# A change to a kernel

A Trainium2 kernel in raw Bass. Each change is traced through the code before it is run; then its result is given, and at the end why.

## The inputs

From the reference program:

~~~python
D_MODEL = 1024
BATCH = 1
SEQ = 256
DEPTH = 2
HEAD_DIM = 64
N_SB_HEADS = 12
SB_WIDTH = N_SB_HEADS * HEAD_DIM
N_MEM_HEADS = 4
MEM_WIDTH = N_MEM_HEADS * HEAD_DIM
MEM_TOKENS = 256
MIX_WIDTH = SB_WIDTH + MEM_WIDTH
POOL_WINDOWS = (2, 4, 8, 16)
N_POOL_GROUPS = len(POOL_WINDOWS)
POOL_WIDTH = SB_WIDTH
POOL_GROUP = POOL_WIDTH // N_POOL_GROUPS
D_FF = -(-8 * D_MODEL // (3 * 256)) * 256
SB_BLOCK = 128
N_A_LAYERS = DEPTH // 2
N_B_LAYERS = DEPTH - N_A_LAYERS
EPS = 1e-6
DEPTH_2 = 1
N_HEADS_A = 8
N_IDX_HEADS = 8
IDX_DIM = 32
TOPK_TOKENS = 256
N_HEADS_B = 8
N_KV_GROUPS_B = 2
HEADS_PER_GROUP = N_HEADS_B // N_KV_GROUPS_B
CMP_BLOCK = 32
CMP_STRIDE = 16
CMP_HIDDEN = 128
SLC_BLOCK = 64
N_SLC_BLOCKS = 16
WINDOW = 512
FORCED_SCORE = 1.0e4
N_BUCKETS = 32
MAX_DISTANCE = 128
D_FF_2 = 4 * D_MODEL
Q_BLOCK_A = 128
Q_BLOCK_B = 64
W_QA = N_HEADS_A * HEAD_DIM
W_KA = HEAD_DIM
W_VA = HEAD_DIM
W_QI = N_IDX_HEADS * IDX_DIM
W_KI = IDX_DIM
W_WI = N_IDX_HEADS
def setup_inputs(seed=0):
    out = dict(first_inputs(seed))
    for name, value in second_inputs(seed + 1).items():
        if name != "x":
            out[name + "_2"] = value
    return out
def setup_inputs(seed=0):
    import zlib
    import numpy as np
    out = dict(_drawn_inputs(seed))
    spreads = {}
    factors = {'mem_norm': 8.0,
     'kv_norm': 2.841,
     'b_norm_mix': 4.897,
     'norm_mix_2': 3.283,
     'cmp_pe_k_2': 8.0,
     'cmp_pe_v_2': 3.078,
     'norm_mlp_2': 3.141,
     'norm_final_2': 2.727}
    for name, (base, spread) in spreads.items():
        noise = np.random.default_rng([zlib.crc32(name.encode()), seed]).standard_normal(out[name].shape)
        drawn = base * np.exp(spread * noise) if base else spread * noise
        out[name] = __import__('jax').numpy.asarray(drawn.astype(out[name].dtype))
    for name, factor in factors.items():
        out[name] = (out[name] * factor).astype(out[name].dtype)
    return out
~~~

## The kernel

This version passes the check below. Parts that the changes do not touch are left out, as marked.

~~~python
from contextlib import ExitStack
import numpy as np
import concourse.bass as bass
from concourse import mybir
S = 256
D = 1024
P = 128
KC = D // P
FF1 = 2816
FF2 = 4096
SB = 768
HD = 64
# ... lines 13 to 21 left out
JOBS = [("in", 4, 2, "act"), ("mem_a", 2, 1, "act"), ("mem_b", 2, 1, "act"), ("a_out", 4, 2, "dve"),
        ("a_gu", 22, 11, "dve"), ("a_down", 11, 2, "dve"), ("kv", 6, 3, "act"), ("q", 4, 2, "act"),
# ... lines 24 to 37 left out
GAMMAS = ["mem_norm", "a_norm_mix", "a_norm_ffn", "kv_norm", "b_norm_mix", "b_norm_ffn", "norm_mix_2",
          "norm_mlp_2", "final_norm"]
GCOL = {n: 8 * i for i, n in enumerate(GAMMAS)}
NGROW = 8 * len(GAMMAS) + SB // P
NORMS = ["a_mix", "mem", "a_ffn", "b_mix", "b_ffn", "final1", "mix2", "mlp2", "final2"]
NORM = {n: i for i, n in enumerate(NORMS)}
SET = {n: i for i, n in enumerate(["a_mix", "mem", "a_ffn", "b_mix", "b_ffn", "mix2", "branches", "mlp2"])}
HALF = {n: i for i, n in enumerate(["a_out", "a_down", "q", "b_out", "b_down", "branch_a", "out2", "down2"])}
A0 = {"mem_a": 0, "mem_b": 4, "nsa": 8, "dsa": 24}
O0 = {"mem_a": 0, "sb": 2, "mem_b": 8, "nsa": 10, "dsa": 14}
def build(nc, A):
# ... lines 49 to 51 left out
    with ctx:
        def sem(name):
            return ctx.enter_context(nc.semaphore(name))
# ... lines 55 to 65 left out
        a_hi = place("a_hi", KC * S, f32r)
        a_lo = place("a_lo", KC * S, f32r)
        m_hi = place("m_hi", KC * S, f32r)
        m_lo = place("m_lo", KC * S, f32r)
        ident = place("ident", P)
        ident_r = place("ident_r", P, f32r)
        gam = place("gam", NGROW + 2)
# ... lines 73 to 105 left out
        poolM = over("poolM", 2 * 4 * S)
        wgrp = over("wgrp", 8 * 192)
        stage = over("stage", 512 + 16)
        gamrow = over("gamrow", P)
        relb = over("relb", 16)
        onehot = over("onehot", 512)
        memPA = over("memPA", 4 * 512)
        cur["at"] = r1
        kvB = over("kvB", 2 * 2 * SB)
        qB = over("qB", 2 * D)
        qTB = over("qTB", 8 * S)
        kTB = over("kTB", 6 * S)
        mkTB = over("mkTB", 512)
        sbE = over("sbE", 2 * 2 * 384)
        sbL = over("sbL", 2 * 2 * 384)
        sbW = over("sbW", 2 * 2 * 384)
        sb_neg_r = place("sb_neg_r", 384, f32r, at=cur["at"])
        cur["at"] += 384
        memPB = over("memPB", 4 * 512)
        cur["at"] = r1
        strip = over("strip", 16 * 384)
        front = over("front", 2 * W_FRONT)
        TT = over("TT", 16 * S)
        prob = over("prob", 2 * 2 * 384)
        ps = ctx.enter_context(nc.psum_tensor("ps", [P, 8, 512], fp32))
        L0, TB, OB = 4, 6, 2
        s_raw = [sem(f"raw_loaded{i}") for i in range(NRAW)]
        s_xl, s_inl, s_inh, s_ino = sem("x_left_loaded"), sem("first_half_loaded"), sem("first_parts_hi"), sem("first_parts_lo")
        s_hi, s_lo, s_mm = sem("hi_split"), sem("lo_split"), sem("unit_multiplied")
        s_gact, s_gdve = sem("groups_emptied_act"), sem("groups_emptied_dve")
        s_x, s_mem, s_cst, s_pin, s_out = (sem(n) for n in ("x_loaded", "mem_loaded", "consts_loaded",
                                                                  "pool_loaded", "out_stored"))
# ... lines 138 to 143 stand in the diff
        s_pool, s_poolc, s_grp = sem("pooled"), sem("pooled_copied"), sem("grouped")
        s_ghi, s_glo = sem("grouped_hi"), sem("grouped_lo")
        s_qk, s_qkc = sem("qk_transposed"), sem("qk_copied")
        s_lg, s_m, s_e, s_p = sem("logits"), sem("row_max"), sem("exps"), sem("probs")
        s_pt, s_ptc, s_pv = sem("probs_transposed"), sem("probsT_copied"), sem("values_mixed")
        s_ohi, s_olo = sem("pair_hi"), sem("pair_lo")
        s_z, s_abs, s_sbe, s_sbl, s_tri, s_wt, s_sbpv = (sem(n) for n in ("sb_scores", "sb_negated", "sb_log1p",
            "sb_softplus", "sb_summed", "sb_weights", "sb_mixed"))
        s_neg, s_qkd, s_ptd = sem("sb_mask_rounded"), sem("qk_copied_dve"), sem("probsT_copied_dve")
        s_sg, s_hb, s_ht, s_hhi, s_hlo = (sem(n) for n in ("gate_act", "hidden", "hidden_transposed",
                                                         "hidden_hi", "hidden_lo"))
        s_x2p, s_x2h, s_x2, s_gel, s_cmpp, s_cmpc = (sem(n) for n in ("cmp_tokens", "cmp_hi", "cmp_lo",
            "cmp_gelu", "cmp_kv", "cmp_kv_copied"))
        s_uarg, s_tanh = sem("gelu_arg"), sem("gelu_tanh")
        s_clg, s_clm, s_cex, s_cp, s_cpt, s_cptc = (sem(n) for n in ("cmp_logits", "cmp_shifted", "cmp_exps",
            "cmp_probs", "cmp_probsT", "cmp_probsT_copied"))
        s_gb, s_ix, s_rl, s_ac = (sem(n) for n in ("head_gates", "index_products", "index_relu",
                                                       "index_summed"))
        s_mx = sem("branches_mixed")
        s_sel = sem("selection_ready")
        s_idr = sem("identity_rounded")
        s_fin, s_fin1, s_fin2 = sem("final_rows"), sem("last_rows_dve"), sem("last_rows_act")
        s_last, s_xadd, s_xg = sem("last_products"), sem("last_added"), sem("last_times_gamma")
        s_ind = sem("cmp_inputs_loaded")
        s_gm = sem("gated_product")
        s_stk, s_acc, s_hid = sem("stack_ready"), sem("cmp_products_copied"), sem("cmp_hidden")
        s_wi, s_gbe, s_cau = sem("index_weights"), sem("head_gate_exps"), sem("index_masked")
        s_peT, s_pec, s_x2t = sem("embeddings_transposed"), sem("embeddings_copied"), sem("cmp_tokens_transposed")
        def tok(t, cols, T):
            return t[:, T * cols:(T + 1) * cols]
        def ch(t, c, n=1):
            return t[:, c * S:(c + n) * S]
        def chT(t, c, T):
            return t[:, c * S + T * P:c * S + (T + 1) * P]
        def bank(b, lo=0, hi=512):
            return ps[:, b, lo:hi]
        def both(t, cols, lo, n=512):
# ... lines 181 to 207 left out
        def x2(n, z=None):
            v = m_hi[:, 966 * n:966 * n + 960].rearrange("p (j z c) -> p j z c", j=16, z=2)
# ... lines 210 to 230 left out
        def _(sp):
# ... lines 232 to 270 left out
            for name in ("a_down", "kv", "q", "b_out"):
# ... lines 272 to 293 left out
        def _(pool):
# ... lines 295 to 303 left out
            for n, kv in enumerate(("k", "v")):
                pool.dma_start(per[16 * n:16 * n + 16, :], A[f"cmp_pe_{kv}_2"].rearrange("(j r) d -> j (r d)", r=2))\
                    .then_inc(s_ind, 16)
                pool.dma_start(w2[:, HD * n:HD * n + HD], A[f"cmp_w2_{kv}_2"]).then_inc(s_ind, 16)
# ... lines 308 to 310 left out
        def _(act):
            A_ = nc.scalar.activation
# ... lines 313 to 317 left out
            def split_hi(us, i=0, n=UNIT):
# ... lines 319 to 321 left out
                A_(ring(w_hi, us)[:, 0:n], ring(raw, us)[:, 0:n], ACT.Copy).then_inc(s_hi, 1)
# ... lines 323 to 325 left out
            def squares(name, src, nb):
                for T in range(2):
                    ins = A_(tok(xn, D, T)[:, 512 * nb:512 * nb + 512], tok(src, D, T)[:, 512 * nb:512 * nb + 512],
                             ACT.Square, scale=D ** -0.5, accum_out=ssq[:, 2 * nb + T:2 * nb + T + 1])
                if nb:
                    ins.then_inc(s_ssq, 1)
            def transposed_hi(k, dsts, banks):
                for r in banks:
                    act.wait_ge(s_tp, 4 * k + r + 1)
                    for j in range(2):
                        for g, hi in dsts:
                            c = 2 * r + j
                            src = bank(4 + r, S * j, S * j + S)
                            if g is None:
                                ins = A_(ch(hi, c), src, ACT.Copy)
                            else:
                                ins = A_(ch(hi, c), src, ACT.Copy, scale=gam[:, g + c:g + c + 1])
                    ins.then_inc(s_nhi, 1)
            def enter_norm(norm, prev, set_, dsts, following):
                split_hi(U0[following])
                split_hi(U0[following] + 1)
                transposed_hi(SET[set_], dsts, (0, 1))
                act.wait_ge(s_gdve, emptied(G0[prev], "dve"))
                squares(norm, x_sb, 0)
                transposed_hi(SET[set_], dsts, (2, 3))
                split_hi(U0[following] + 2)
                act.wait_ge(s_gdve, emptied(G0[prev] + 1, "dve"))
                squares(norm, x_sb, 1)
            def mem_exps(stage, h):
                act.wait_ge(s_m, A0[stage] + h + 1)
                for T in range(2):
                    ins = A_(mem_probs(stage, h, S * T, S * T + S), bank(MEM_L[stage][h // 2] + h % 2, S * T, S * T + S), ACT.Exp,
                             bias=m_max[h][:, T:T + 1], accum_out=m_sum[h][:, T:T + 1])
                ins.then_inc(s_e, 1)
            def mem_copy(stage, p):
                act.wait_ge(s_pt, A0[stage] + 2 * p + 1)
                A_(mem_probsT(2 * p), bank(MEM_T[stage][p]), ACT.Copy).then_inc(s_ptc, 1)
            def mem_hi(stage, p):
                pair_hi((O0[stage] + p, 6 + p), s_pv, A0[stage] + 2 * p + 2, a_hi if stage == "mem_a" else m_hi)
            def pair_hi(end, sem_, val, into=m_hi):
                o, c = end
                act.wait_ge(sem_, val)
                A_(ch(into, c), bank(out_bank(o), 0, S), ACT.Copy).then_inc(s_ohi, 1)
            act.wait_ge(s_cst, 32)
            A_(ident_r[:, :], ident[:, :], ACT.Copy).then_inc(s_idr, 1)
            act.wait_ge(s_gamT, 1)
            A_(gam[:, 0:NGROW], bank(0, 0, NGROW), ACT.Copy).then_inc(s_gam, 1)
# ... lines 373 to 379 left out
            def empty_group(g, view, norm, func=ACT.Copy, hi=512):
                act.wait_ge(s_rst, NORM["mix2" if norm == "front" else norm] + 1)
                for T in range(2):
                    ins = A_(view[:, T], bank(2 * PAIR[g] + T, 0, hi), func, scale=rst[norm][:, T:T + 1])
                ins.then_inc(s_gact, 1)
            k_x, k_m = SET["a_mix"], SET["mem"]
            to_a, to_m = [(GCOL["a_norm_mix"], a_hi)], [(GCOL["mem_norm"], m_hi)]
            def part_hi(n):
# ... lines 388 to 390 left out
                A_(w_hi[:, v], raw[:, v], ACT.Copy).then_inc(s_hi if n == 3 else s_inh, 1)
# ... lines 392 to 423 left out
            for r in range(4):
                act.wait_ge(s_pool, r + 1)
                A_(poolT[0:96, 512 * r:512 * r + 512], ps[0:96, 4 + r, :], ACT.Copy).then_inc(s_poolc, 1)
            def grouped_hi(c):
                act.wait_ge(s_grp, c + 1)
                g = 8 * len(GAMMAS) + c
                A_(ch(a_hi, c), bank(c % 2, 0, S), ACT.Copy, scale=gam[:, g:g + 1]).then_inc(s_ghi, 1)
            def q_copy(k, dst, b, scale):
                act.wait_ge(s_qk, k + 1)
                A_(dst, bank(b), ACT.Copy, scale=scale).then_inc(s_qkc, 1)
# ... lines 434 to 437 left out
            A_(stage[0:16, 0:512], ps[0:16, 6, 0:512], ACT.Copy).then_inc(s_tab, 1)
# ... lines 439 to 456 left out
            def gated_act(name, done, norm):
                def body(bs, i, last=False, final=False, entry=False):
                    b_of = bs + 2 * i
                    if not last:
                        for q in range(1 if entry else 0, 1 if final else 2):
                            split_hi(U0[name] + 2 * bs + 2 + q, i)
                        if entry:
                            act.wait_ge(s_rst, NORM[norm] + 1)
                        act.wait_ge(s_mm, U0[name] + 2 * bs + 2 + 4 * i)
                        if not isinstance(b_of, int) or b_of >= 2:
                            act.wait_ge(s_gdve, emptied(G0[name] - 1, "dve") + b_of - 1)
                        for T in range(2):
                            g0 = 1024 * (bs % 2) + 256 * T
                            ins = A_(mlp_a[:, g0:g0 + 256], bank(2 * PAIR[G0[name] + bs] + T, 0, 256), ACT.Sigmoid,
                                     scale=rst[norm][:, T:T + 1])
                        ins.then_inc(s_sg, 1)
                        if final:
                            split_hi(U0[name] + 2 * bs + 3)
                    if last or not isinstance(b_of, int) or b_of >= 1:
                        b = bs - 1
                        act.wait_ge(s_ht, done + b + 1 + 2 * i)
                        A_(h_hi[:, bass.ds(512 * b + 1024 * i, 512)], bank(4 + b % 2), ACT.Copy).then_inc(s_hhi, 1)
                body(0, 0, entry=True)
                with act.Fori(0, 4) as i:
                    body(1, i)
                    body(2, i)
                body(9, 0)
                body(10, 0, final=True)
                body(11, 0, last=True)
            enter_norm("a_ffn", "a_out", "a_ffn", [(GCOL["a_norm_ffn"], a_hi)], "a_gu")
            act.wait_ge(s_tabd, 16)
            act.preload_act_table(ACT.Sigmoid)
            gated_act("a_gu", 0, "a_ffn")
# ... lines 490 to 496 stand in the diff
                if b < 2:
                    split_hi(U0["kv"] + 2 * b + 3)
                act.wait_ge(s_mm, U0["kv"] + 2 * b + 2)
                empty_group(G0["kv"] + b, both(kvB, 2 * SB, 512 * b), "b_mix")
            split_hi(U0["q"] + 1)
            rest("q", 4)
            for r in range(4):
                t, c = B_ROUNDS[r]
                q_copy(2 + r, ch({"k": kTB, "m": mkTB}[t], c, 2), 4 + r, 1.0)
            split_hi(U0["b_out"])
            split_hi(U0["b_out"] + 1)
            act.wait_ge(s_half, HALF["q"] + 1)
            empty_group(G0["q"], both(qB, D, 0), "b_mix")
            act.preload_act_table_set("natural_log_exp_and_others")
            act.wait_ge(s_sbc, 16)
            A_(sb_neg_r[:, :], sb_neg, ACT.Copy).then_inc(s_neg, 1)
            q_copy(6, ch(qTB, 0, 2), 4, HD ** -0.5)
            act.wait_ge(s_mm, U0["q"] + 4)
            empty_group(G0["q"] + 1, both(qB, D, 512), "b_mix")
            def sb_softplus(p):
                powered = []
                for e in range(2):
                    act.wait_ge(s_abs, 2 * p + e + 1)
                    v = sb_half(sbE, p, e)
                    chain[0] += 1
                    A_(v, v, ACT.Exp).then_inc(s_act, 1)
                    powered.append(chain[0])
                for e in range(2):
                    act.wait_ge(s_act, powered[e])
                    v = sb_half(sbE, p, e)
                    A_(v, v, ACT.Ln, bias=1.0).then_inc(s_sbe, 1)
            def sb_weights(p):
# ... lines 529 to 531 left out
                A_(sbW[:, 768 * (p % 2):768 * (p % 2) + 768].rearrange("p (z n) -> p z n", z=2),
# ... lines 533 to 553 left out
            enter_norm("b_ffn", "b_out", "b_ffn", [(GCOL["b_norm_ffn"], a_hi)], "b_gu")
# ... lines 555 to 557 left out
            enter_norm("final1", "b_down", "mix2", [(GCOL["norm_mix_2"], a_hi)], "front")
# ... lines 559 to 566 left out
            def index_relu(h):
# ... lines 568 to 570 left out
                A_(pt[:, 512 * (h % 2):512 * (h % 2) + 384], bank(INDEX_BANK[h % 3], 0, 384), ACT.Relu).then_inc(s_rl, 1)
            def cmp_copy(n):
                act.wait_ge(s_mm, U0[("cmp_k", "cmp_v")[n]] + 1)
                A_(acc[:, 256 * n:256 * n + 256], ps[0:60, 7, 256 * n:256 * n + 256], ACT.Copy).then_inc(s_acc, 1)
            def x2_hi(n):
                act.wait_ge(s_x2p, n + 1)
                A_(x2(n, 0), x2_tokens(n), ACT.Copy).then_inc(s_x2h, 1)
# ... lines 578 to 584 left out
            A_(peT, bank(4, 0, 32), ACT.Copy).then_inc(s_pec, 1)
# ... lines 586 to 590 left out
            q_copy(10, ch(TT, 8, 2), 4, 1.0)
            q_copy(11, ch(TT, 10, 2), 5, 1.0)
# ... lines 593 to 602 left out
            A_(gb.rearrange("p (t n) -> p t n", t=2), both(front, W_FRONT, C_GB, 24), ACT.Exp, scale=-1.0)\
# ... lines 604 to 607 left out
            A_(gth, ga2, ACT.Exp, scale=-2.0).then_inc(s_tanh, 1)
# ... lines 609 to 611 left out
            q_copy(12, ch(TT, 4, 2), 5, HD ** -0.5)
            q_copy(13, ch(TT, 6, 2), 6, HD ** -0.5)
            act.wait_ge(s_cmpp, 1)
            A_(kcmpT, bank(7, 0, 30), ACT.Copy)
            A_(vcmp, bank(7, 128, 256), ACT.Copy).then_inc(s_cmpc, 1)
            split_hi(U0["gates"] + 1)
            q_copy(14, ch(TT, 12, 2), 4, 1.0)
            front_block("front_a", 0, U0["front_a"] + 2, 0)
            q_copy(15, ch(TT, 14, 2), 7, 1.0)
            act.wait_ge(s_clm, 1)
            A_(pc_v, pc_v, ACT.Exp).then_inc(s_cex, 1)
# ... lines 623 to 627 left out
            for p in range(n + 3):
                if 2 <= p < n + 2:
                    act.wait_ge(s_pv, a0 + 2 * p - 6)
                    for e in range(2):
                        act.wait_ge(s_pt, a0 + 2 * p - 3 + e)
                        A_(probT_of(p - 2, e), bank(TB + e, 0, 384), ACT.Copy).then_inc(s_ptc, 1)
                if p < n:
                    for e in range(2):
                        a = a0 + 2 * p + e
                        act.wait_ge(s_m, a + 1)
                        for T, (lo, hi) in enumerate(CAUSAL):
                            v = prob_of(p, e, lo, hi)
                            ins = A_(v, v, ACT.Exp, bias=nmax[e][:, T:T + 1], scale=-1.0,
                                     accum_out=rsum[e][:, T:T + 1])
                        ins.then_inc(s_e, 1)
                if p == 0:
                    q_copy(16, ch(TT, 0, 2), 6, HD ** -0.5)
                if p == 1:
                    q_copy(17, ch(TT, 2, 2), 7, HD ** -0.5)
                    act.wait_ge(s_cpt, 1)
                    A_(pct[:, :], bank(6), ACT.Copy).then_inc(s_cptc, 1)
# ... lines 649 to 655 left out
            for n in (1, 0):
                v = both(gates, 2 * D, D * n, D)
                A_(v, v, ACT.Sigmoid).then_inc(s_sig, 1)
            presplit("branch_a")
            split_hi(U0["out2"])
            transposed_hi(SET["branches"], [(None, a_hi)], (0, 1))
            split_hi(U0["out2"] + 1)
            transposed_hi(SET["branches"], [(None, a_hi)], (2, 3))
            rest("out2", 4)
            enter_norm("mlp2", "out2", "mlp2", [(GCOL["norm_mlp_2"], a_hi)], "up2")
            def up2(bs, i, last=False, final=False, entry=False):
                b_of = bs + 2 * i
                if not last:
# ... lines 669 to 675 left out
                    for T in range(2):
                        r0 = 1024 * (bs % 2) + 512 * T
                        ins = A_(mlp_a[:, r0:r0 + 512], bank(2 * PAIR[G0["up2"] + bs] + T), ACT.Relu,
                                 scale=rst["mlp2"][:, T:T + 1])
# ... lines 680 to 682 left out
                if last or not isinstance(b_of, int) or b_of >= 1:
                    b = bs - 1
                    act.wait_ge(s_ht, 22 + b + 1 + 2 * i)
                    A_(h_hi[:, bass.ds(1024 * b + 2048 * i, 1024)],
                       ps[:, 4 + 2 * (b % 2):6 + 2 * (b % 2), :].rearrange("p z n -> p (z n)"), ACT.Copy)\
# ... lines 688 to 697 left out
            def last_squares(T):
                for nb in range(2):
                    act.wait_ge(s_xadd, 2 * T + nb + 1)
                    ins = A_(tok(kvm, D, T)[:, 512 * nb:512 * nb + 512], tok(x_sb, D, T)[:, 512 * nb:512 * nb + 512],
                             ACT.Square, scale=D ** -0.5, accum_out=ssq[:, 2 * nb + T:2 * nb + T + 1])
                ins.then_inc(s_ssq, 1)
            def last_rows(T):
# ... lines 705 to 707 left out
                A_(v, v, ACT.Copy, scale=rst["final2"][:, T:T + 1]).then_inc(s_fin2, 1)
# ... lines 709 to 713 left out
        def _(dve):
# ... lines 715 to 720 left out
            def split_lo(us, i=0, n=UNIT):
                dve.wait_ge(s_hi, us + 1 + 4 * i)
                V.tensor_tensor(ring(w_lo, us)[:, 0:n], ring(raw, us)[:, 0:n],
                                ring(w_hi, us)[:, 0:n].bitcast(fp32), ALU.subtract).then_inc(s_lo, 1)
# ... lines 725 to 730 left out
            def inverse_rms(name, tile=None):
# ... lines 732 to 735 left out
                link(V.tensor_scalar(y.bitcast(i32), v.bitcast(i32), -0.5, float(0x5F3759DF), ALU.mult, ALU.add))
                link(V.scalar_tensor_tensor(g, v, -0.5, y, ALU.mult, ALU.mult))
                for step in range(3):
                    link(V.tensor_tensor(e, g, y, ALU.mult))
                    ins = V.scalar_tensor_tensor(y, e, 1.5, y, ALU.add, ALU.mult)
                    if step < 2:
                        ins.then_inc(s_dve, 1)
                        chain[0] += 1
                        link(V.scalar_tensor_tensor(g, e, 1.5, g, ALU.add, ALU.mult))
                return ins
            def transposed_lo(k, dsts, banks):
                for r in banks:
                    dve.wait_ge(s_nhi, 4 * k + r + 1)
                    for j in range(2):
                        for g, hi, lo in dsts:
                            c = 2 * r + j
                            src, h = bank(4 + r, S * j, S * j + S), ch(hi, c).bitcast(fp32)
                            if g is None:
                                ins = V.tensor_tensor(ch(lo, c), src, h, ALU.subtract)
                            else:
                                ins = V.scalar_tensor_tensor(ch(lo, c), src, gam[:, g + c:g + c + 1], h,
                                                             ALU.mult, ALU.subtract)
                    ins.then_inc(s_nlo, 1)
# ... lines 759 to 767 left out
            def enter_norm(norm, prev, units, set_, dsts, following):
                split_lo(U0[following])
                add_to_x(prev, units, 0)
                transposed_lo(SET[set_], dsts, (0,))
                add_to_x(prev, units, 1)
                transposed_lo(SET[set_], dsts, (1,))
                split_lo(U0[following] + 1)
                transposed_lo(SET[set_], dsts, (2, 3))
                split_lo(U0[following] + 2)
                inverse_rms(norm).then_inc(s_rst, 1)
            def pair_lo(end, hi=m_hi, lo=m_lo):
                o, c = end
                dve.wait_ge(s_ohi, o + 1)
                V.tensor_tensor(ch(lo, c), bank(out_bank(o), 0, S), ch(hi, c).bitcast(fp32),
                                ALU.subtract).then_inc(s_olo, 1)
# ... lines 783 to 790 left out
            def mem_norm(stage, h):
                dve.wait_ge(s_e, A0[stage] + h + 1)
                link(V.reciprocal(m_rec[h], m_sum[h]))
                for T in range(2):
                    v = mem_probs(stage, h, S * T, S * T + S)
                    ins = V.tensor_scalar(v, v, m_rec[h][:, T:T + 1], None, ALU.mult)
# ... lines 797 to 800 left out
            def mem_lo(stage, p):
                pair_lo((O0[stage] + p, 6 + p), *((a_hi, a_lo) if stage == "mem_a" else (m_hi, m_lo)))
# ... lines 803 to 809 left out
            g1, g2 = GCOL["norm_mix_2"], GCOL["final_norm"]
            V.tensor_tensor(gam[:, g1:g1 + 8], gam[:, g1:g1 + 8], gam[:, g2:g2 + 8], ALU.mult).then_inc(s_dve, 1)
            chain[0] += 1
            k_x, k_m = SET["a_mix"], SET["mem"]
            to_a, to_m = [(GCOL["a_norm_mix"], a_hi, a_lo)], [(GCOL["mem_norm"], m_hi, m_lo)]
            def part_lo(n):
                dve.wait_ge(*((s_hi, 1) if n == 3 else (s_inh, n + 1)))
                v = slice(FIRST_PARTS[n], FIRST_PARTS[n] + 512)
                V.tensor_tensor(w_lo[:, v], raw[:, v], w_hi[:, v].bitcast(fp32), ALU.subtract)\
# ... lines 819 to 839 left out
            def grouped_lo(c):
                dve.wait_ge(s_ghi, c + 1)
                g = 8 * len(GAMMAS) + c
                V.scalar_tensor_tensor(ch(a_lo, c), bank(c % 2, 0, S), gam[:, g:g + 1], ch(a_hi, c).bitcast(fp32),
                                       ALU.mult, ALU.subtract).then_inc(s_glo, 1)
# ... lines 845 to 863 left out
            def gated_dve(name, done, norm):
                def body(bs, i, last=False, final=False, entry=False):
                    b_of = bs + 2 * i
                    if not last:
                        for q in range(1 if entry else 0, 1 if final else 2):
                            split_lo(U0[name] + 2 * bs + 2 + q, i)
                        dve.wait_ge(s_sg, done + b_of + 1)
                        q = PAIR[G0[name] + bs]
                        g, h = (t[:, 1024 * (bs % 2):1024 * (bs % 2) + 512] for t in (mlp_a, mlp_b))
                        def times(dst, lo, sem_):
                            for T in range(2):
                                ins = V.scalar_tensor_tensor(dst[:, 256 * T:256 * T + 256], bank(2 * q + T, lo, lo + 256),
                                                             rst[norm][:, T:T + 1], g[:, 256 * T:256 * T + 256],
                                                             ALU.mult, ALU.mult)
                            ins.then_inc(sem_, 1)
                        times(g, 0, s_gm)
                        dve.wait_ge(s_gm, done + b_of + 1)
                        if not isinstance(b_of, int) or b_of >= 2:
                            dve.wait_ge(s_ht, done + b_of - 1)
                        times(h, 256, s_gdve)
                        if final:
                            split_lo(U0[name] + 2 * bs + 3)
                    if last or not isinstance(b_of, int) or b_of >= 1:
                        b = bs - 1
                        dve.wait_ge(s_hhi, done + b + 1 + 2 * i)
                        cols = bass.ds(512 * b + 1024 * i, 512)
                        V.tensor_tensor(h_lo[:, cols], bank(4 + b % 2), h_hi[:, cols].bitcast(fp32), ALU.subtract)\
                            .then_inc(s_hlo, 1)
                body(0, 0, entry=True)
                with dve.Fori(0, 4) as i:
                    body(1, i)
                    body(2, i)
                body(9, 0)
                body(10, 0, final=True)
                body(11, 0, last=True)
            enter_norm("a_ffn", "a_out", 4, "a_ffn", [(GCOL["a_norm_ffn"], a_hi, a_lo)], "a_gu")
# ... lines 900 to 907 stand in the diff
            rest("q", 4)
            presplit("b_out")
            def q_copy(k, dst, b):
                dve.wait_ge(s_qk, k + 1)
                V.tensor_scalar(dst, bank(b), HD ** -0.5, None, ALU.mult).then_inc(s_qkd, 1)
            def sb_negated(p):
                for e in range(2):
                    dve.wait_ge(s_z, 2 * p + e + 1)
                    z = bank(SB_BANK[p % 3] + e, 0, 384)
                    if p >= 2:
                        dve.wait_ge(s_sbl, 2 * p - 3 + e)
                    V.tensor_scalar(sb_half(sbE, p, e).bitcast(i32), z.bitcast(i32), -2 ** 31, None, ALU.bitwise_or)                        .then_inc(s_abs, 1)
            def sb_plus(p):
                for e in range(2):
                    dve.wait_ge(s_sbe, 2 * p + e + 1)
                    if p >= 2:
                        dve.wait_ge(s_tri, 2 * p - 3 + e)
                    V.scalar_tensor_tensor(sb_half(sbL, p, e), bank(SB_BANK[p % 3] + e, 0, 384), 0.0,
                                           sb_half(sbE, p, e), ALU.max, ALU.add).then_inc(s_sbl, 1)
            def sb_lo(p):
                pair_lo((O0["sb"] + p, p))
            q_copy(7, ch(qTB, 2, 2), 5)
            sb_negated(0)
            sb_negated(1)
            sb_plus(0)
            q_copy(8, ch(qTB, 4, 2), 4)
            q_copy(9, ch(qTB, 6, 2), 5)
            for p in range(5):
                sb_plus(p + 1)
                if p + 2 < 6:
                    sb_negated(p + 2)
                else:
# ... lines 940 to 956 left out
            enter_norm("b_ffn", "b_out", 4, "b_ffn", [(GCOL["b_norm_ffn"], a_hi, a_lo)], "b_gu")
            gated_dve("b_gu", 11, "b_ffn")
            rest("b_down", 11)
            def final_rows(name, dst, load_no, sem_):
                dve.wait_ge(s_gfin, 16 * load_no)
                for T in range(2):
                    ins = V.scalar_tensor_tensor(tok(dst, D, T), tok(x_sb, D, T), rst[name][:, T:T + 1], gfin[:, :],
                                                 ALU.mult, ALU.mult)
                    if load_no == 2 or T:
                        ins.then_inc(s_fin, 1)
            enter_norm("final1", "b_down", 11, "mix2", [(GCOL["norm_mix_2"], a_hi, a_lo)], "front")
            dve.wait_ge(s_rst, NORM["final1"] + 1)
            dve.wait_ge(s_tp, 4 * SET["mix2"] + 4)
# ... lines 970 to 972 left out
            V.tensor_tensor(rst["front"], rst["mix2"], rst["final1"], ALU.mult).then_inc(s_rst, 1)
# ... lines 974 to 988 left out
            def x2_lo(n):
                dve.wait_ge(s_x2h, n + 1)
                V.tensor_tensor(x2(n, 1), x2_tokens(n), x2(n, 0).bitcast(fp32), ALU.subtract).then_inc(s_x2, 1)
# ... lines 992 to 999 left out
            V.tensor_scalar(wi.rearrange("p (t n) -> p t n", t=2), both(front, W_FRONT, C_WI, 8), (8 * 32) ** -0.5, None,
                            ALU.mult).then_inc(s_wi, 1)
            split_lo(U0["front_a"])
            def index_sum(h):
                dve.wait_ge(s_rl, h + 1)
                dve.wait_ge(*((s_ac, h) if h else (s_wi, 1)))
                for T, (lo, hi) in enumerate(CAUSAL):
# ... lines 1007 to 1009 left out
                    if h == 0:
                        ins = V.tensor_scalar(s_, r, w, None, ALU.mult)
                    else:
                        ins = V.scalar_tensor_tensor(s_, r, w, s_, ALU.mult, ALU.add)
# ... lines 1014 to 1024 left out
            link(V.tensor_tensor(ga2, ga1, ga1, ALU.mult))
            link(V.tensor_scalar(ga2, ga2, 0.044715, 1.0, ALU.mult, ALU.add))
            link(V.tensor_tensor(ga2, ga2, ga1, ALU.mult))
            V.tensor_scalar(ga2, ga2, float(np.sqrt(2.0 / np.pi)), -40.0, ALU.mult, ALU.max).then_inc(s_uarg, 1)
# ... lines 1029 to 1033 left out
            V.tensor_tensor(gel, gth, ga1, ALU.mult).then_inc(s_gel, 1)
# ... lines 1035 to 1073 left out
            V.tensor_tensor(pc_v, pc_v, per_row(cmx), ALU.subtract).then_inc(s_clm, 1)
# ... lines 1075 to 1081 left out
            link(V.tensor_tensor(crec.rearrange("p (t n) -> p t n", t=2), crec.rearrange("p (t n) -> p t n", t=2),
                                 gb.rearrange("p (t n) -> p t n", t=2)[:, :, 0:8], ALU.mult))
            V.tensor_tensor(pc_v, pc_v, per_row(crec), ALU.mult).then_inc(s_cp, 1)
            for p in range(n + 3):
# ... lines 1086 to 1106 left out
                if p < n:
# ... lines 1108 to 1111 left out
                    for e in range(2):
                        dve.wait_ge(s_dve, inverted[e])
                        for T, (lo, hi) in enumerate(CAUSAL):
                            v, r = prob_of(p, e, lo, hi), rrec[e][:, T:T + 1]
                            if u["gate"] is None:
                                ins = V.tensor_scalar(v, v, r, None, ALU.mult)
                            else:
                                g = 24 * T + u["gate"] + e
                                ins = V.tensor_scalar(v, v, r, gb[:, g:g + 1], ALU.mult, ALU.mult)
# ... lines 1121 to 1125 left out
                if p == max(TOP_STEPS):
                    dve.wait_ge(s_dve, replaced)
                    V.tensor_scalar(sel[:, 0:384], sc[:, 0:384], TAKEN, NEG, ALU.not_equal, ALU.mult).then_inc(s_sel, 1)
# ... lines 1129 to 1132 left out
            for nb in range(2):
                v = gv[:, :, D + 512 * nb:D + 512 * nb + 512]
                V.tensor_tensor(v, v, pair_banks(PAIR[G0["branch_b"] + nb]), ALU.mult).then_inc(s_gdve, 1)
# ... lines 1136 to 1138 left out
            for nb in range(2):
# ... lines 1140 to 1142 left out
                V.tensor_tensor(va, va, pair_banks(PAIR[G0["branch_a"] + nb]), ALU.mult).then_inc(s_gdve, 1)
# ... lines 1144 to 1147 left out
                transposed_lo(SET["branches"], [(None, a_hi, a_lo)], (2 * nb, 2 * nb + 1))
            rest("out2", 4)
            enter_norm("mlp2", "out2", 4, "mlp2", [(GCOL["norm_mlp_2"], a_hi, a_lo)], "up2")
            def up2(bs, i, last=False, final=False, entry=False):
                b_of = bs + 2 * i
                if not last:
# ... lines 1154 to 1159 left out
                    V.tensor_tensor(mlp_b[:, 1024 * (bs % 2):1024 * (bs % 2) + 1024], r, r, ALU.mult)\
# ... lines 1161 to 1163 left out
                if last or not isinstance(b_of, int) or b_of >= 1:
# ... lines 1165 to 1167 left out
                    V.tensor_tensor(h_lo[:, cols], ps[:, 4 + 2 * (b % 2):6 + 2 * (b % 2), :].rearrange("p z n -> p (z n)"),
                                    h_hi[:, cols].bitcast(fp32), ALU.subtract).then_inc(s_hlo, 1)
# ... lines 1170 to 1183 left out
            def last_gamma(T, nb):
                dve.wait_ge(s_xadd, 2 * T + nb + 1)
                cols = slice(512 * nb, 512 * nb + 512)
                V.tensor_tensor(tok(xn, D, T)[:, cols], tok(x_sb, D, T)[:, cols], gfin[:, cols], ALU.mult)\
                    .then_inc(s_xg, 1)
            def last_rows(T):
# ... lines 1190 to 1192 left out
                V.tensor_scalar(v, v, rst["final2"][:, T:T + 1], None, ALU.mult).then_inc(s_fin1, 1)
# ... lines 1194 to 1199 left out
        def _(pe):
            MM = nc.tensor.matmul
            def group_free(g):
                before = [h for h in range(g) if PAIR[h] == PAIR[g]]
                if before:
                    e = EMPTIED_BY[before[-1]]
                    pe.wait_ge(s_gact if e == "act" else s_gdve, emptied(before[-1], e))
            def mult_pieces(us, pieces, parts, first, last, before=None, need=None):
                wp = [ring(t, us) for t in (w_hi, w_lo)]
                for n, (c, b, wd, off) in enumerate(pieces):
                    if before and n in before:
                        before[n]()
                    if need:
                        need(c)
# ... lines 1214 to 1218 left out
            def block_unit(us, i, q, g, parts, wd=512, nk=4, before=None, need=None):
                pe.wait_ge(s_lo, us + 1 + 4 * i)
                mult_pieces(us, [(nk * q + k, 2 * PAIR[g], wd, wd * k) for k in range(nk)], parts, 0, KC - 1,
                            before, need).then_inc(s_mm, 1)
            def wide_job(name, n, parts, c0=0, before=None, need=None, tail=None, between=None,
# ... lines 1224 to 1226 left out
                def columns(j, nb, ks=(0, 1)):
                    return mult_pieces(U0[name] + j, [(c0 + 2 * j + k, 2 * PAIR[g + nb], 512, D * k + 512 * nb)
                                                      for k in ks], parts, *lim, need=need)
# ... lines 1230 to 1251 left out
                for j in range(first_j, last_j):
# ... lines 1253 to 1257 left out
                    calls = dict(before.get(j, {})) if before else {}
# ... lines 1259 to 1268 left out
                    else:
                        mult_pieces(us, pieces, parts, *lim, before=calls, need=need)\
# ... lines 1271 to 1297 left out
            def block_job(name, n, parts, before=None, need=None):
                for b in range(n):
                    group_free(G0[name] + b)
                    for q in range(2):
                        block_unit(U0[name] + 2 * b + q, 0, q, G0[name] + b, parts,
                                   before=before if b + q == 0 else None, need=need if b == 0 else None)
            def normed(set_):
                seen = set()
                def need(c):
                    if c // 2 not in seen:
                        seen.add(c // 2)
                        pe.wait_ge(s_nlo, 4 * SET[set_] + c // 2 + 1)
                return need
# ... lines 1311 to 1323 left out
            MH, AH, HH = (m_hi, m_lo), (a_hi, a_lo), (h_hi, h_lo)
# ... lines 1325 to 1330 left out
            def mem_flip(r):
                def call():
                    pe.wait_ge(s_mem, 16)
                    pe.wait_ge(s_nlo, 4 * SET["a_mix"] + r + 1)
                    flips(lambda T: tok(memx, D, T), (r,))
                return call
            wide_job("in", 4, AH, before={r: {3: mem_flip(r)} for r in range(4)}, need=normed("a_mix"),
                     in_parts=True)
            block_job("mem_a", 1, MH, need=normed("mem"))
# ... lines 1340 to 1349 left out
            def memory_piece(n):
# ... lines 1351 to 1355 left out
                ins = mult_pieces(us, [(n, 2 * PAIR[G0["mem_b"]], 512, 512 * (n % 4))], MH, 0, KC - 1)
# ... lines 1357 to 1450 left out
            wide_job("a_out", 4, AH, need=mixed_a, tail=x_flips("a_out", 0))
            def gated_pe(name, done, set_, prev):
                need = normed(set_)
                def mult(bs, i):
# ... lines 1455 to 1460 left out
                    for q in range(2):
                        block_unit(U0[name] + 2 * bs + q, i, q, G0[name] + bs, AH,
                                   before={2: x_flips(prev, 1)} if start and q == 0 else None,
                                   need=need if start else None)
                def flip(bs, i, bound=False):
                    b_of = bs + 2 * i
                    pe.wait_ge(s_gdve, emptied(G0[name] - 1, "dve") + b_of + 1)
                    if not isinstance(b_of, int) or b_of >= 2 or done:
                        if not (isinstance(b_of, int) and done + b_of < 2):
                            pe.wait_ge(s_hlo, done + b_of - 1)
                    h = mlp_b[:, 1024 * (bs % 2):1024 * (bs % 2) + 512]
                    for c in range(2):
                        for T in range(2):
                            ins = nc.tensor.transpose(bank(4 + bs % 2, S * c + P * T, S * c + P * T + P),
                                                      h[:, 256 * T + P * c:256 * T + P * c + P], ident[:, :])
                    ins.then_inc(s_ht, 1)
                mult(0, 0)
                mult(1, 0)
                flip(0, 0)
                with pe.Fori(0, 4) as i:
                    mult(2, i)
                    flip(1, i)
                    mult(3, i)
                    flip(2, i)
                mult(10, 0)
                flip(9, 0)
                return lambda: flip(10, 0)
            a_last_flip = gated_pe("a_gu", 0, "a_ffn", "a_out")
            def hidden(done):
                return lambda c: pe.wait_ge(s_hlo, done + c // 2 + 1)
            wide_job("a_down", 11, HH, need=hidden(0), between=a_last_flip, tail=x_flips("a_down", 0))
            block_job("kv", 3, AH, before={2: x_flips("a_down", 1)}, need=normed("b_mix"))
            srcs = {"q": lambda c, T: tok(qB, D, T)[:, P * c:P * c + P],
                    "k": lambda c, T: tok(kvB, 2 * SB, T)[:, P * c:P * c + P], "m": mem_keys(1)}
# ... lines 1495 to 1500 stand in the diff
            keys_in, q_left = emptied(G0["kv"] + 1, "act"), emptied(G0["q"], "act")
            def first_queries():
# ... lines 1503 to 1509 stand in the diff
                if p >= 3:
                    pe.wait_ge(s_wt, p - 2)
                banks = [SB_BANK[p % 3] + e for e in range(2)]
                for e in range(2):
                    MM(bank(banks[e], 0, 384), ident_r[:, :], sb_neg_r[:, :], start=True, stop=False,
                       skip_group_check=True)
                for e in range(2):
                    r = slice(64 * e, 64 * e + 64)
                    MM(bank(banks[e], 0, 256), kTB[r, c:c + P], qTB[r, c:c + S], start=False, stop=False,
                       skip_group_check=True)
                for e in range(2):
                    r = slice(64 * e, 64 * e + 64)
                    MM(bank(banks[e], 256, 384), kTB[r, c + P:c + S], qTB[r, c + P:c + S], start=False, stop=False,
                       skip_group_check=True).then_inc(s_z, 1)
            def sb_sums(p):
                for e in range(2):
                    b = SB_BANK[p % 3] + e
                    pe.wait_ge(s_sbl, 2 * p + e + 1)
                    MM(bank(b, 0, 256), sb_tri, sb_half(sbL, p, e, 0, 256), start=False, stop=False,
                       skip_group_check=True)
                    MM(bank(b, 128, 256), sb_ones, sb_half(sbL, p, e, 256, 384), start=False, stop=False,
                       skip_group_check=True)
                    MM(bank(b, 256, 384), sb_tri, sb_half(sbL, p, e, 256, 384), start=False, stop=True,
                       skip_group_check=True).then_inc(s_tri, 1)
            def sb_values(p):
                o = O0["sb"] + p
                pe.wait_ge(s_wt, p + 1)
                pe.wait_ge(s_olo, o - 1)
                outs = [ps[64 * e:64 * e + 64, OB + o % 2, 0:S] for e in range(2)]
                for e in range(2):
                    v0 = SB + HD * (2 * p + e)
                    MM(outs[e], tok(kvB, 2 * SB, 0)[:, v0:v0 + HD], sb_half(sbW, p, e, 0, 256), start=True, stop=False)
# ... lines 1542 to 1552 left out
            b_round(6, q_left + 1)()
            b_round(7, q_left + 1)()
# ... lines 1555 to 1573 left out
            wide_job("b_out", 4, MH, tail=x_flips("b_out", 0))
            b_last_flip = gated_pe("b_gu", 11, "b_ffn", "b_out")
            wide_job("b_down", 11, HH, need=hidden(11), between=b_last_flip, tail=x_flips("b_down", 0))
# ... lines 1577 to 1590 left out
            def cmp_products(n):
# ... lines 1592 to 1596 left out
                for j in range(16):
                    at = 966 * n + 60 * j
                    ins = MM(ps[0:66, 7, 256 * n:256 * n + 256].rearrange("p (z n) -> p z n", z=2), m_hi[:, at:at + 66],
# ... lines 1600 to 1661 left out
            def front_a_piece(n):
# ... lines 1663 to 1667 left out
                ins = mult_pieces(us, [(n, 2 * PAIR[g], 512, 512 * (n % 4))], AH, 0, KC - 1)
                if n % 4 == 3:
                    ins.then_inc(s_mm, 1)
            def gate_piece(n):
# ... lines 1672 to 1677 left out
                ins = mult_pieces(us, [(4 * (u % 2) + k, 2 * PAIR[g], 512, 512 * k)], AH, 0, KC - 1)
                if k == 3:
                    ins.then_inc(s_mm, 1)
            for b in range(3):
                group_free(G0["front"] + b)
                for q in range(2):
                    block_unit(U0["front"] + 2 * b + q, 0, q, G0["front"] + b, AH,
                               before={(0, 0): {2: x_flips("b_down", 1)}, (2, 0): {2: cmp_flips}}.get((b, q)),
                               need=normed("mix2") if b == 0 else None)
            cmp_products(0)
            group_free(G0["front_rest"])
            block_unit(U0["front_rest"], 0, 0, G0["front_rest"], AH, wd=192, nk=8, before={4: index_inputs})
# ... lines 1690 to 1791 left out
            wide_job("branch_b", 2, MH, c0=4)
# ... lines 1793 to 1798 left out
            wide_job("branch_a", 2, MH, tail=mix_flips(0))
            wide_job("out2", 4, AH, before={0: {2: mix_flips(1)}}, need=normed("branches"), tail=x_flips("out2", 0))
            up_need = normed("mlp2")
            def up_mult(bs, i):
# ... lines 1803 to 1808 left out
                for q in range(2):
                    block_unit(U0["up2"] + 2 * bs + q, i, q, G0["up2"] + bs, AH,
                               before={2: x_flips("out2", 1)} if start and q == 0 else None,
                               need=up_need if start else None)
# ... lines 1813 to 1831 left out
            wide_job("down2", 16, HH, need=lambda c: pe.wait_ge(s_hlo, 22 + c // 4 + 1),
# ... lines 1833 to 1894 left out
def kernel(**inputs):
# ... lines 1896 to 1911 left out
    for name, w in (("mem_a", blocks(raw["a_w_mem_kv"][0])), ("mem_b", blocks(raw["b_w_mem_kv"][0])),
                    ("in", wide(raw["a_w_in"][0])), ("a_out", wide(raw["a_w_out"][0])),
                    ("a_gu", gated(raw["a_w_gu"][0])), ("a_down", wide(raw["a_w_down"][0])),
                    ("kv", blocks(raw["w_kv"])), ("q", wide(raw["b_w_q"][0])), ("b_out", wide(raw["b_w_out"][0])),
                    ("b_gu", gated(raw["b_w_gu"][0])), ("b_down", wide(raw["b_w_down"][0])),
                    ("front", blocks(w_in_2[:, 0:2048])),
                    ("front_rest", w_in_2[:, 2048:W_FRONT].reshape(KC, P, 192).transpose(1, 0, 2).reshape(P, -1)),
                    ("cmp", np.concatenate([raw[f"cmp_w1_{k}_2"][0].reshape(16, P, P).transpose(1, 0, 2)
                                            .reshape(P, UNIT) for k in "kv"], axis=0)),
# ... lines 1921 to 1936 left out
~~~

## The check

Each version is built for the chip and then run in the instruction-level simulator with its race detector on. The run must end, and the outputs must be finite and agree with the reference within bounds. A version can fail by a data race, a semaphore race, a deadlock, NaN or inf, wrong values, a read of memory that it has not written, or a refusal by the build. The simulator fills memory that was never written with NaN and refuses most reads of bytes that still belong to an earlier tile. The race detector takes semaphore waits and drains, with what follows from them, as order. Queue order serves between TensorE's matmuls and transposes, except in the row-tile case below; on another engine it does not order a compute instruction's write after an earlier compute instruction's read, whatever the distance. It also counts as data races, when nothing orders them, two engines on one PSUM bank and 32-partition quadrant, reads included; two matmuls from different row tiles of one tiling mode into one bank and quadrant; and two Pool instructions in which different Q7 cores both read or both write the same 16 partitions, the cores being counted from each operand's start partition. A wait on an engine's compute instruction covers its earlier compute instructions. Most reads of SBUF or PSUM bytes last written under another tensor's name are refused, padding included.

## Change 1, to the kernel above

~~~diff
--- before.py
+++ after.py
@@ -138,6 +138,7 @@
         s_tabp, s_tab, s_tabd, s_strip = sem("table_product"), sem("table_copied"), sem("table_stored"), sem("strips_loaded")
         s_gamT, s_gam = sem("gamma_transposed"), sem("gamma_copied")
         s_ssq, s_rst, s_half, s_sig = sem("squares_summed"), sem("rms_inverted"), sem("half_multiplied"), sem("gates_ready")
+        s_qnh, s_qnl = sem("query_rows_hi"), sem("query_rows_lo")
         s_tp, s_nhi, s_nlo = sem("normed_transposed"), sem("normed_hi"), sem("normed_lo")
         s_dve, s_act = sem("dve_chain"), sem("act_chain")
         s_gfin, s_tin, s_sbc = sem("final_gamma_loaded"), sem("table_inputs_loaded"), sem("sb_consts_loaded")
@@ -490,7 +491,12 @@
             for j in range(2, 10):
                 split_hi(U0["a_down"] + j)
             split_hi(U0["a_down"] + 10)
-            enter_norm("b_mix", "a_down", "b_mix", [(GCOL["kv_norm"], a_hi), (GCOL["b_norm_mix"], m_hi)], "kv")
+            enter_norm("b_mix", "a_down", "b_mix", [(GCOL["kv_norm"], a_hi)], "kv")
+            for c in range(KC):
+                g = GCOL["b_norm_mix"] + c
+                ins = A_(ch(m_hi, c), bank(4 + c // 2, S * (c % 2), S * (c % 2) + S), ACT.Copy, scale=gam[:, g:g + 1])
+                if c % 2:
+                    ins.then_inc(s_qnh, 1)
             for b in range(3):
                 if b:
                     split_hi(U0["kv"] + 2 * b + 2)
@@ -900,8 +906,15 @@
             dve.wait_ge(s_tabd, 16)
             gated_dve("a_gu", 0, "a_ffn")
             rest("a_down", 11)
-            enter_norm("b_mix", "a_down", 11, "b_mix", [(GCOL["kv_norm"], a_hi, a_lo), (GCOL["b_norm_mix"], m_hi, m_lo)],
-                       "kv")
+            enter_norm("b_mix", "a_down", 11, "b_mix", [(GCOL["kv_norm"], a_hi, a_lo)], "kv")
+            for c in range(KC):
+                if c % 2 == 0:
+                    dve.wait_ge(s_qnh, c // 2 + 1)
+                g = GCOL["b_norm_mix"] + c
+                ins = V.scalar_tensor_tensor(ch(m_lo, c), bank(4 + c // 2, S * (c % 2), S * (c % 2) + S), gam[:, g:g + 1],
+                                             ch(m_hi, c).bitcast(fp32), ALU.mult, ALU.subtract)
+                if c % 2:
+                    ins.then_inc(s_qnl, 1)
             for j in range(3, 6):
                 split_lo(U0["kv"] + j)
             presplit("q")
@@ -1495,6 +1508,8 @@
             def b_round(r, after):
                 def call():
                     pe.wait_ge(s_gact, after)
+                    if r < 4:
+                        pe.wait_ge(s_qnl, r + 1)
                     t, c0 = B_ROUNDS[r]
                     two_chunks(4 + (r if r < 4 else r % 2), lambda c, T: srcs[t](c0 + c, T))
                 return call
@@ -1503,7 +1518,7 @@
                 pe.wait_ge(s_qkc, 6)
                 b_round(4, q_left)()
                 b_round(5, q_left)()
-            wide_job("q", 4, MH, before={0: {1: b_round(0, keys_in), 3: b_round(1, keys_in)},
+            wide_job("q", 4, MH, need=lambda c: pe.wait_ge(s_qnl, c // 2 + 1), before={0: {1: b_round(0, keys_in), 3: b_round(1, keys_in)},
                                          1: {0: b_round(2, keys_in), 2: b_round(3, keys_in)}}, tail=first_queries)
             def sb_scores(p):
                 c = S * p
~~~

### Trace

1. Hunks in order.
   - Hunk 1 adds two semaphores, `s_qnh` and `s_qnl`.
   - Hunk 2 (ScalarE) takes the `m_hi` destination out of `enter_norm("b_mix", ...)`. After that call it adds eight scaled copies, bank `4 + c // 2` into `ch(m_hi, c)`, with `s_qnh` raised on each odd c.
   - Hunk 3 (VectorE) does the same for `m_lo`: it waits on `s_qnh`, reads the same banks and `m_hi`, and raises `s_qnl`.
   - Hunk 4 (TensorE) makes `b_round(r)` wait `s_qnl >= r + 1` for r < 4. These rounds write banks 4 to 7.
   - Hunk 5 gives `wide_job("q", ...)` a `need` on `s_qnl`.

2. Counts. ScalarE raises `s_qnh` at c = 1, 3, 5, 7, reaching 4. VectorE waits 1, 2, 3, 4 at c = 0, 2, 4, 6 and raises `s_qnl` to 4. The q job needs `c // 2 + 1`, which for c = 0, 3, 7 is 1, 2, 4. The top value is 4 in every case, and each semaphore has one raising engine. The counts agree.

3. Operands. The ScalarE copy reads fp32 PSUM and writes f32r SBUF with a `gam` pointer scale, the form `transposed_hi` already used. The VectorE instruction has one PSUM tensor input and one SBUF tensor input, plus a pointer scalar, so the limit of one tensor input from PSUM holds. Spans are `S * (c % 2)` to `+ S`, that is 0..256 or 256..512 of one bank. The columns GCOL + 0..7 match the old ones. The operands are legal and the arithmetic is unchanged.

4. Does `q` read `m_hi`/`m_lo` before they are written? `wide_job("q", 4, MH, need=...)` waits on `s_qnl`. VectorE raises it after waiting on `s_qnh`, so each raise covers both the hi and the lo chunk. Ordered.

5. Can `b_round(0)` overwrite bank 4 before the late readers finish? It waits `s_qnl >= 1`, raised by the last VectorE read of bank 4, which itself follows the ScalarE copies of c = 0 and 1. For r = 3 the wait is 4, covering bank 7. Rounds 4 and 5 come later in the TensorE queue. This edge is closed by the new wait.

6. Can it deadlock? The new ScalarE copies have no wait of their own. VectorE waits only for them, then goes on to `split_lo(U0["kv"] + j)` for j = 3 to 5. The third kv unit was already split inside `enter_norm`, and the fourth is split after the copies on both engines. TensorE's kv job needs `s_nlo`, raised inside VectorE's `enter_norm`, before any `s_qnh` wait. No cycle appears.

7. Now the banks themselves. Previously one `s_nhi` raise followed both hi copies of a round, and VectorE's reads of that bank waited on it. Now `s_nhi` follows only the `a_hi` copies, so VectorE may begin `transposed_lo` on bank 4 + r while ScalarE still has its `m_hi` reads of that bank ahead. What orders ScalarE's late read after VectorE's `a_lo` read?

8. ScalarE's order is: split kv+0, split kv+1, `transposed_hi` (0, 1), wait `s_gdve` for the first group, squares 0, `transposed_hi` (2, 3), split kv+2, wait `s_gdve` for `G0[prev] + 1`, squares 1, then the new copies c = 0..7. VectorE's order is: `split_lo`, `add_to_x` 0, `transposed_lo` (0,), `add_to_x` 1, `transposed_lo` (1,), `split_lo` kv+1, `transposed_lo` (2, 3), `split_lo` kv+2, `inverse_rms`.

9. Bank 4 (c = 0, 1). ScalarE's last `s_gdve` wait is for the second group of `a_down`, whose emptying is `add_to_x(prev, units, 1)`. That stands after `transposed_lo(..., (0,))` on VectorE, and a wait on an engine's compute instruction covers its earlier compute instructions. Bank 4 is ordered.

10. Bank 5 (c = 2, 3). VectorE's read is `transposed_lo(..., (1,))`, after `add_to_x` 1, so that wait does not cover it. Could `s_tp` for rounds 2 and 3 carry the order? TensorE issues `x_flips("a_down", 1)` at piece 2 of the first kv unit, and `before[n]()` runs ahead of `need(c)`. Only need(0), which is `s_nlo >= 4k + 1`, has then been met. Round 1 is not included. The body of `split_hi` for kv+2 is partly left out. Were its slot wait to name the first kv unit, bank 5 would be covered, since that unit uses c = 0..3. Bank 5 therefore depends on unseen lines.

11. Banks 6 and 7 (c = 4..7). VectorE's reads are `transposed_lo(SET[set_], dsts, (2, 3))`, waiting on `s_nhi >= 4k + 3` and `4k + 4`. ScalarE raises these in `transposed_hi(..., (2, 3))`, then runs a split, squares 1 and the late copies. To order the late copies behind VectorE, ScalarE would need `s_nlo >= 4k + 3` for bank 6 and `4k + 4` for bank 7, or something after them: `s_lo` for kv+2, `s_rst` for b_mix, or `s_mm` for the second kv unit (c = 4..7). The wait on `s_rst` stands in `empty_group`, after the new copies.

12. Could the hidden wait in `split_hi(U0["kv"] + 2)` be on that second unit, kv+1? The same function split kv+0 and then kv+1 back to back, before any round was copied. A ring of one slot would make kv+1 wait for the product of kv+0, whose `need` requires `s_nlo`, and hence the ScalarE copies queued behind it, so it would hang. The ring has at least two slots, and the kv+2 split can wait at most on kv+0, which needs rounds 0 and 1 only. The hidden lines cannot close bank 6 or 7.

13. The reverse direction is no better: VectorE's `a_lo` read of bank 6 does not wait for the `m_hi` copy, since `s_nhi` is raised before it and `s_qnh` is waited on only after `enter_norm`. Both operands span partitions 0..127, so every quadrant is shared. The PSUM page of the Trainium skill says a ScalarE read with a VectorE read on one bank and quadrant raises `PSUM_COLLISION` and mostly returns wrong data. The check counts reads too.

14. The new pair among themselves: VectorE reads bank 4 + r for `m_lo` after `s_qnh >= r + 1`, while ScalarE moves on to the next bank. ScalarE's later bank 4 + r reads are the `q_copy` calls behind `s_qk`, which follow TensorE's `s_qnl` wait. No further conflict.

15. Weighing: counts, operands, values and liveness hold. The unordered reads of banks 6 and 7 by ScalarE (`m_hi`, c = 4..7) and VectorE (`a_lo`, rounds 2 and 3) stand on every schedule as a missing edge, with bank 5 likely as well. The forecast is a data race by PSUM bank conflict, met at the b_mix norm before the kv work ends.

Verdict before the run: it fails with a data race (chance of passing: 4 in 100).

### Result

The version failed with a data race.

~~~text
PsumBankConflict: PSUM bank conflict (core 0): Activation READ(ps) and the earlier DVE READ(ps) both use PSUM bank 5, partitions 0-31, and nothing orders them: the earlier instruction is DVE instruction #200 and engine Activation is only synchronized with DVE instructions through #198.
Prior Instruction I-2036 : DVE TensorScalarPtr out=[dt.float32r@a_lo_53_set+768:[[2048, 128], [1, 256]]] in=[dt.float32@ps_set+2816:[[4096, 128], [1, 256]], dt.float32@gam_58_set+27:[[80, 128], [1, 1]], dt.float32@a_hi_52_set+768:[[2048, 128], [1, 256]]] op0=AluOpType.mult reverse0=False op1=AluOpType.subtract reverse1=False apply_transpose=False is_tensor_scalar_addr=False is_scalar_tensor_tensor=True is_tensor_tensor_scan=False negate_second_output=False  update:S[normed_lo]++1
Current Instruction I-819 : ACT Activation out=[dt.float32r@m_hi_54_set+512:[[2048, 128], [1, 256]]] in=[dt.float32@ps_set+2560:[[4096, 128], [1, 256]], 0, dt.float32@gam_58_set+34:[[80, 128], [1, 1]], 0] func=ActivationFunctionType.Copy 
~~~

## Trying a fix

Steps 10 and 11 found this. ScalarE reads `ps`+2560 (bank 5, c = 2) for `m_hi`+512. VectorE #200 reads `ps`+2816 (c = 3) for `a_lo`+768 and raises `normed_lo`. ScalarE is ordered only through #198. Each late copy needs its round's `s_nlo`; banks 6 and 7 share the slip.

~~~diff
--- before.py
+++ after.py
@@ -495,4 +495,6 @@
             for c in range(KC):
                 g = GCOL["b_norm_mix"] + c
+                if c % 2 == 0:
+                    act.wait_ge(s_nlo, 4 * SET["b_mix"] + c // 2 + 1)
                 ins = A_(ch(m_hi, c), bank(4 + c // 2, S * (c % 2), S * (c % 2) + S), ACT.Copy, scale=gam[:, g:g + 1])
                 if c % 2:
~~~

The four waits put ScalarE's late reads of banks 4 to 7 behind VectorE's `a_lo` reads, and `s_qnh` already orders the following `m_lo` reads. VectorE raises all four `s_nlo` counts before its first `s_qnh` wait, and they need only earlier ScalarE work, so no cycle appears. The counts match those in `normed("b_mix")`. The remaining risk is a second fault hidden in left-out lines, such as another user of banks 4 to 7. Chance of passing: 88 in 100.

The patched version passed the check.

The run confirms that the four waits order the two reads of banks 4 to 7, with no deadlock or second fault; the patched version was not run on a chip. The patch cures the fault: each late copy waits for the `a_lo` reads of its own bank. Bank 4 was already ordered, as step 9 found, so the wait for round 0 adds no needed order. The forecast's "they need only earlier ScalarE work" is false: `transposed_hi` waits for `s_tp`, which TensorE's flips raise.

## Why change 1 failed

Two engines may not use one PSUM bank and quadrant unordered, reads against reads included. The check's rules say so, and the PSUM page of the Trainium skill agrees. Before the change the `a_hi` and the `m_hi` copies of a round all preceded its `s_nhi` raise, so VectorE's wait on that raise protected the bank. A chip could raise the error and return wrong data if the reads overlap; not run.

The trace in hindsight. The forecast was right. Steps 7, 8 and 11 hold and decided it: `s_nhi` covers only the `a_hi` copies, and ScalarE's last known wait on VectorE is `s_gdve` for the second group.

Step 10 left bank 5 to unseen lines of `split_hi`; the message settles that they do not order it. Steps 11 and 12 find banks 6 and 7 unordered as well. The report stops at bank 5, so no run showed those pairs failing; the patched version's waits for rounds 2 and 3 cover them.

To carry over. When one of two copies out of a PSUM bank moves behind the semaphore raise that followed both, check that the moved read and the other engine's read of that bank and quadrant are still ordered, one way or the other, since two reads also conflict there.
